# A change to a kernel

A Trainium2 kernel in raw Bass. Each change is traced through the code before it is run; then its result is given, and at the end why.

## The inputs

From the reference program:

~~~python
D_MODEL = 2048
BATCH = 1
SEQ = 256
DEPTH = 2
N_MIXERS = 3
EPS = 1e-6
Q_BLOCK = 128
MLSTM_HEADS = 8
MLSTM_DV = D_MODEL // MLSTM_HEADS
MLSTM_DQK = MLSTM_DV // 2
MLSTM_CHUNK = 128
MLSTM_CONV = 3
MLSTM_QK_CH = 2 * MLSTM_HEADS * MLSTM_DQK
MLSTM_COLS = MLSTM_QK_CH + 2 * MLSTM_HEADS * MLSTM_DV + 4 * MLSTM_HEADS
MLA_HEADS = D_MODEL // 128
MLA_NOPE = 128
MLA_ROPE = 64
MLA_DV = 128
MLA_KV_RANK = 512
ROPE_BASE = 10000.0
MLA_COLS = MLA_HEADS * (MLA_NOPE + MLA_ROPE) + MLA_KV_RANK + MLA_ROPE
DIL_GROUPS = ((128, 1), (512, 4), (2048, 16))
DIL_HEADS = D_MODEL // 256
DIL_DH = 128
DIL_COLS = len(DIL_GROUPS) * 3 * DIL_HEADS * DIL_DH
N_EXPERTS = 16
N_GROUPS = 4
EXPERTS_PER_GROUP = N_EXPERTS // N_GROUPS
TOP_K = 2
D_EXPERT = D_MODEL // 4
kernel_name = "hybrid_mlstm_mla_dilated_moe_encoder"
~~~

The reference program's inputs, by name, type and shape:

~~~text
x: float32 [1, 256, 2048]
norm_mix: float32 [2, 2048]
norm_ffn: float32 [2, 2048]
a_w_in: float32 [1, 2048, 6176]
a_conv_w: float32 [1, 3, 2048]
a_gate_b: float32 [1, 32]
a_out_norm: float32 [1, 2048]
a_w_out: float32 [1, 2048, 2048]
b_w_in: float32 [1, 2048, 3648]
b_kv_norm: float32 [1, 512]
b_w_ukv: float32 [1, 512, 4096]
b_q_norm: float32 [1, 192]
b_k_norm: float32 [1, 192]
b_w_out: float32 [1, 2048, 2048]
c_w_in: float32 [0, 2048, 9216]
c_q_norm: float32 [0, 3, 128]
c_k_norm: float32 [0, 3, 128]
c_w_out: float32 [0, 1024, 2048]
router_w: float32 [2048, 16]
router_b: float32 [16]
moe_w_gate: float32 [2, 16, 2048, 512]
moe_w_up: float32 [2, 16, 2048, 512]
moe_w_down: float32 [2, 16, 512, 2048]
~~~

## The kernel

This version passes the check below. Parts that the changes do not touch are left out, as marked.

~~~python
import concourse.bass as bass
from concourse import mybir
from contextlib import ExitStack
P = 128
D = 2048
SEQ = 256
NT = SEQ // P
DC = D // P
EPS = 1e-6
UNIT_K = 4
UNIT_C = 512
RING = 8
# ... lines 13 to 27 left out
N_EXP = 16
N_GRP = 4
PER_GRP = N_EXP // N_GRP
F = 512
FC = F // P
PAIRS = N_EXP // 2
SLOTS = 64
EXTRA = SEQ // SLOTS - 1
OVER_PAIRS = EXTRA * (N_EXP // 2)
PAIR_UNITS = 24
LAYER_PAIRS = PAIRS + OVER_PAIRS
# ... lines 39 to 54 left out
V_ALL = 132
U_QK = 0
U_V = U_QK + 16
U_O = U_V + 16
U_AOUT = U_O + 16
# ... lines 60 to 65 stand in the diff
U_MOE1 = U_BOUT + 16
PAIR_Q = 2 * DQ_B
# ... lines 68 to 73 stand in the diff
        elif u < U_CKV:
            s = (u - U_MOE0) % WIDE
        elif u < U_MOE1:
            s = (u - U_CKV) % RING
# ... lines 78 to 84 stand in the diff
PLACE, TURN = places()
S_CKV = U_MOE0
S_PAIRS = S_CKV + 4
S_BOUT = S_PAIRS + 5 * (HEADS_B // 2)
S_ALL = S_BOUT + 16
# ... lines 90 to 95 left out
OVER_DVE = (("sel_ready", 1), ("xg_ready", 4), ("a_ready", 2), ("sct_ready", 1), ("x_added", 8), ("y_low", 4))
# ... lines 97 to 102 left out
class Chain:
    def __init__(self, eng, sem, base=0):
        self.eng, self.sem, self.base, self.n = eng, sem, base, 0
    def __call__(self, ins):
        self.n += 1
        ins.then_inc(self.sem, 1)
        self.eng.wait_ge(self.sem, self.base + self.n)
def trunk(nc, w, out):
# ... lines 111 to 117 left out
    with ctx:
# ... lines 119 to 121 left out
        def sem(name):
            if name not in sems:
                sems[name] = ctx.enter_context(nc.semaphore(name))
            return sems[name]
# ... lines 126 to 128 left out
        def at(name, offset, shape, dt=f32):
            return nc.alloc_sbuf_tensor_at(name, shape, dt, offset=offset)
        def sb(name, shape, dt=f32):
# ... lines 132 to 136 left out
            return at(name, offset, shape, dt)
        X = sb("X", [P, NT, D])
        XN = sb("XN", [P, NT, D])
        XTH = sb("XTH", [P, DC, SEQ], f32r)
        over_at = top[0]
        XTL = sb("XTL", [P, DC, SEQ], f32r)
# ... lines 143 to 154 stand in the diff
        VFF = sb("VFF", [P, 2, DC])
        RB = sb("RB", [P, N_EXP])
        SSQ = sb("SSQ", [P, 8])
        FLAG = sb("FLAG", [P, 2], i32)
        SM = sb("SM", [P, 2, 8])
# ... lines 160 to 165 left out
        SSB = sb("SSB", [P, NT, D // UNIT_C])
        PS = ctx.enter_context(nc.psum_tensor("PS", [P, 8, 512], f32))
# ... lines 168 to 171 left out
        area_at = top[0]
        AREA = sb("AREA", [P, AREA_W])
        WGP = [at(f"WG_{n}", area_at + 4 * a, [P, DC, P], f32r) for n, a in (("hi", 4096), ("lo", 6144))]
        WKRP = [at(f"WKR_{n}", area_at + 4 * a, [P, DC, ROPE], f32r) for n, a in (("hi", 10680), ("lo", 11704))]
        CKH = at("CKH", area_at + 4 * 11704, [P, RC, SEQ], f32r)
        CKL = at("CKL", area_at + 4 * 12728, [P, RC, SEQ], f32r)
        def carve(whole, limit, sizes):
            at_, views = 0, {}
            for name, shape in sizes:
# ... lines 181 to 183 left out
                v = whole[:, at_:at_ + n]
# ... lines 185 to 192 left out
        XNF = XN[:, :, :].rearrange("p t d -> p (t d)")
        a_ = carve(AREA, AREA_W, [
            ("QKT", (DC, SEQ)), ("VA", (NT, HEADS_A, VW)), ("R", (SEQ,)), ("COLT", (8, ROW)), ("MP", (8,)),
            ("RSEL", (2, 2 * SEQ)), ("KW", (2, P)), ("CS", (2, VW)), ("Z", (2, SEQ)),
            ("NS", (4, VW)), ("DEN", (8,)), ("DT", (2, SEQ)), ("OGS", (NT, UNIT_C))])
        a_["WG"] = a_["RSEL"][:, 0, :].rearrange("p (c n) -> p c n", c=DC)
        a_["T"] = a_["OGS"]
        HTH = at("HTH", area_at, [P, DC, SEQ], f32r)
        HTL = at("HTL", area_at + 4 * DC * SEQ, [P, NT, HEADS_A // 2, 2 * VW], f32r)
        RS = [at(f"RS_{n}", area_at + 4 * (8808 + SEQ * 2 * n), [P, 2 * SEQ], f32r) for n in range(2)]
        XT0 = at("XT0", over_at, [P, DC, SEQ])
# ... lines 204 to 206 left out
        b_ = carve(AREA, 11704, [
            ("OT", (DC, SEQ)), ("KVP", (2 * NT, UNIT_C)), ("QP", (NT, PAIR_Q)), ("QG", (DQ_B,)), ("KG", (DQ_B,)),
            ("KR", (NT, ROPE)), ("KRT", (NT, ROPE)), ("KRR", (NT, ROPE)), ("SS", (8,)), ("RT", (8,)), ("RN", (8,)),
            ("HB", (3072,))])
        b_.update(carve(AREA, DC * SEQ, [("CKV", (NT, RANK)), ("FREE", (DC, ROPE)), ("T", (2, 512)), ("JUNK", (RANK,))]))
        b_["WKR"] = AREA[:, 9656:10680].rearrange("p (c n) -> p c n", c=DC)
# ... lines 213 to 220 left out
        SQ = XNF[:, 3072:4096]
        m_ = carve(AREA, 9392, [
            ("XT", (DC, SEQ)), ("SEL", (2, P)), ("SELG", (2, P)), ("XG", (DC, P)), ("SIG", (F,)), ("A", (F,)),
            ("AT", (FC, P)), ("GP", (NT, 2)), ("GS", (1,)),
            ("SC", (NT, N_EXP)), ("SR", (NT, N_EXP)), ("MK", (NT, N_EXP)), ("GATE", (NT, N_EXP)),
# ... lines 226 to 231 stand in the diff
        def head_slots(v, g, cols):
            return v[:, :, :].rearrange("p (y s) n -> p s y n", y=2)[:, 2 * g:2 * g + 2, :, cols]
        def pair_slots(v):
            return v.rearrange("p (s y n) -> p s y n", s=2, y=2)
        rows_ = carve(AREA, AREA_W, [("ROWS", (P,)), ("ROWS2", (P,))])
        ROWS, ROWS2 = rows_["ROWS"], rows_["ROWS2"][0:16, :]
        def hb(p, at, shape):
# ... lines 239 to 241 left out
            v = HB[p][:, at:at + n]
# ... lines 243 to 256 left out
        def vec(at, n=1):
            return VEC[:, ds(at, n)]
        def vec4(at):
            return VEC[:, at:at + 4].unsqueeze(2).broadcast_to([P, 4, P])
        def ps4(bank):
            return PS[:, bank, :].rearrange("p (a b) -> p a b", a=4)
        def unit_arrived(eng, u, i=0):
# ... lines 264 to 274 stand in the diff
            return PAIR_Q if S_PAIRS <= s < S_BOUT and (s - S_PAIRS) % 5 < 4 else UNIT_C
        block = ctx.enter_context(nc.Block())
# ... lines 277 to 291 stand in the diff
            def matrix(base, view, blocks, first_col):
                def body(i):
                    for n in range(8):
                        c = first_col + UNIT_C * (2 * i + n // 4)
                        unit(base + n, view[n % 4][:, :, ds(c, UNIT_C)], i)
                if base == 0:
                    body(0)
                    small_loads()
                    base, first_col, blocks = base + 8, first_col + 2 * UNIT_C, blocks - 2
                if blocks == 2:
                    body(0)
                else:
                    with sp.Fori(0, blocks // 2) as i:
                        body(i)
            def k_view(m):
                return m.rearrange("(q k p) c -> q p k c", p=P, k=UNIT_K)
# ... lines 308 to 337 stand in the diff
                sp.dma_start(CON[:, C_TRI:C_ALL], w["consts"][:, C_TRI:C_ALL]).then_inc(sem("tables_loaded"), 16)
                sp.dma_start(RW[:, :, :], w["router_w"].rearrange("(c p) n -> p c n", p=P)).then_inc(sem("router_loaded"), 16)
                sp.dma_start(RB[:, :], w["router_b"].rearrange("(a n) -> a n", a=1).broadcast_to([P, N_EXP]))\
                    .then_inc(sem("router_loaded"), 16)
                sp.wait_ge(sem("wg_zeroed"), 3)
                for d in range(2):
                    for y in range(2):
                        sp.dma_start(GBC[32 * d:32 * d + HEADS_A, y:y + 1],
                                     w["a_gate_b"][0, (2 * d + y) * HEADS_A:(2 * d + y + 1) * HEADS_A]
                                     .rearrange("(h a) -> h a", a=1)).then_inc(sem("gate_bias"), 16)
            for t in range(NT):
                sp.dma_start(X[:, t, :], w["x"][0, t * P:(t + 1) * P, :]).then_inc(sem(f"x_loaded_{t}"), 16)
# ... lines 350 to 354 left out
            for n, (b, k) in enumerate(HEAD_ORDER):
                unit(U_AOUT + n, a_out[k][:, :, ds(UNIT_C * b, UNIT_C)])
            experts(0, U_MOE0)
            b_in = k_view(w["b_w_in"][0])
            sp.dma_start(b_["WKR"], w["b_w_in"][0].rearrange("(c p) n -> p c n", p=P)[:, :, Q_COLS + RANK:])\
                .then_inc(sem("wkr_loaded"), 16)
            for n in range(4):
                unit(U_CKV + n, b_in[n][:, :, Q_COLS:Q_COLS + RANK])
            ukv = w["b_w_ukv"][0].rearrange("(k p) c -> p k c", p=P)
            for i in range(HEADS_B // 2):
                for n in range(4):
                    unit(U_PAIRS + 5 * i + n, b_in[n][:, :, i * PAIR_Q:(i + 1) * PAIR_Q])
                if i == 0:
                    sp.wait_ge(sem("x_final"), 8)
                    sp.dma_start(b_["QG"], w["b_q_norm"].broadcast_to([P, DQ_B])).then_inc(sem("qk_gains"), 16)
                    sp.dma_start(b_["KG"], w["b_k_norm"].broadcast_to([P, DQ_B])).then_inc(sem("qk_gains"), 16)
                unit(U_PAIRS + 5 * i + 4, ukv[:, :, i * UNIT_C:(i + 1) * UNIT_C])
            b_out = k_view(w["b_w_out"][0])
            for n, (b, k) in enumerate(OUT_ORDER):
                unit(U_BOUT + n, b_out[k][:, :, ds(UNIT_C * b, UNIT_C)])
            experts(1, U_MOE1)
            for d in range(4):
                sp.wait_ge(sem("x_final"), 8 + 2 * d + 2)
                cols = slice(UNIT_C * d, UNIT_C * (d + 1))
                sp.dma_start(out.rearrange("b (t p) d -> p (b t) d", p=P)[:, :, cols], X[:, :, cols]).then_inc(sem("stored"), 16)
# ... lines 380 to 387 stand in the diff
            for g in range(4):
                pool.wait_ge(sem("x0_hi"), g + 1)
                o = (slice(None), slice(4 * g, 4 * g + 4), slice(0, P))
                pool.tensor_tensor(XTL[o], XNT[:, g, :, :], XTH[o], ALU.subtract).then_inc(sem("x0_low"), 1)
# ... lines 392 to 396 left out
            for l in range(2):
# ... lines 398 to 409 left out
                flag = pool.value_load(FLAG[0:1, l:l + 1], min_val=0, max_val=1)
                wg, wu = gate_rows(l)
                wd = down_rows(l)
                with pool.If(flag > 0):
# ... lines 414 to 421 stand in the diff
                                pool.dma_start(flat(OV[n % 4]), src).then_inc(sem(f"over_loaded_{l}_{n % 4}"), 16)
        @block.tensor
        def _(pe):
            used = sem("unit_used")
# ... lines 426 to 430 left out
            def three(out, l, r, first, last):
                pe.matmul(out, l[0], r[0], start=first, stop=False)
                pe.matmul(out, l[0], r[1], start=False, stop=False)
                return pe.matmul(out, l[1], r[0], start=False, stop=last)
            def token_unit(s, banks, lhs, k0, first, last, i=0):
                pe.wait_ge(sem("lo_ready"), s + 1 + 8 * i)
                n = width(s)
                for kk in range(UNIT_K):
                    for t in range(NT):
                        part = (HI[s % 2][:, kk, 0:n], LO[PLACE[stream(s)]][:, kk, 0:n])
                        mm = three(PS[:, banks[t], 0:n], lhs(k0 + kk, t), part,
                                   first and kk == 0, last and kk == UNIT_K - 1)
                mm.then_inc(used, 1)
            def XTP(k, t):
                return XTH[:, k, t * P:(t + 1) * P], XTL[:, k, t * P:(t + 1) * P]
            def HTP(k, t):
                g, kk = divmod(k, 4)
                return HTH[:, 2 * g + kk // 2 + 8 * (kk % 2), t * P:(t + 1) * P], HTL[:, t, g, kk * P:(kk + 1) * P]
            def CKT(k, t):
                return CKH[:, k, t * P:(t + 1) * P], CKL[:, k, t * P:(t + 1) * P]
            def router_side(l, free, before):
                def turn(b):
                    for t in range(NT):
                        pe.wait_ge(sem(free), before + 2 * b + t + 1)
                        for k in range(4):
                            c = 4 * b + k
                            last = pe.transpose(PS[:, 4 + t, k * P:(k + 1) * P], X[:, t, c * P:(c + 1) * P], IDENT)
                        last.then_inc(sem("x_turned"), 1)
                def logits(b):
                    for t in range(NT):
                        pe.wait_ge(sem("x_columns"), 8 * l + 2 * b + t + 1)
                        for c in range(4 * b, 4 * b + 4):
                            last = pe.matmul(PS[:, 6 + t, 0:N_EXP], XTF[l][:, c, t * P:(t + 1) * P], RW[:, c, :],
                                             start=(c == 0), stop=(c == DC - 1))
                    return last
                return turn, logits
# ... lines 467 to 472 left out
            for n in range(8):
# ... lines 474 to 478 left out
                for k in range(4):
                    c = 4 * g + k
                    last = pe.transpose(PS[:, n, k * P:(k + 1) * P], X[:, t, c * P:(c + 1) * P], IDENT)
# ... lines 482 to 488 left out
            for b in range(4):
                for n in range(4):
# ... lines 491 to 497 left out
                    for ch in range(4):
                        if b >= 2 and n == 0:
                            pe.wait_ge(sem("qk_free"), 4 * (b - 2) + ch + 1)
                        for kk in range(UNIT_K):
                            k = UNIT_K * n + kk
# ... lines 503 to 505 left out
                    last.then_inc(used, 1)
# ... lines 507 to 532 left out
            for h in range(HEADS_A):
# ... lines 534 to 549 left out
                else:
                    pe.wait_ge(sem("v_free"), 2 * (D // UNIT_C))
# ... lines 552 to 572 left out
                if h % 2 == 0 and h:
                    for t in range(NT):
                        pe.wait_ge(sem("xn_ready"), h - 1 + t)
                        turn_tokens(XN, h // 2 - 1, t, 1 - t)
# ... lines 577 to 582 left out
            def head_unit(k):
                b, n = HEAD_ORDER[k]
                chunks_ready("h", n)
                token_unit(U_AOUT + k, OUT_BANKS[0][b], HTP, UNIT_K * n, n == 0, n == 3)
            turn, logits = router_side(0, "aout_free", 0)
# ... lines 588 to 593 left out
            for t in range(NT):
                pe.wait_ge(sem("xn_ready"), 7 + t)
                turn_tokens(XN, 3, t, 2 + t)
# ... lines 597 to 601 left out
            logits(0)
            turn(1)
            head_unit(9)
            logits(1)
# ... lines 606 to 611 left out
            logits(2)
# ... lines 613 to 615 left out
            logits(3).then_inc(sem("logits"), 1)
            def route(l):
                pe.wait_ge(sem("mask_ready"), l + 1)
                MK = m_["MK"]
# ... lines 620 to 622 left out
                pe.matmul(PS[:, 1, 2 * N_EXP:3 * N_EXP], ONES, MK[:, 0, :], start=True, stop=False)
                pe.matmul(PS[:, 1, 2 * N_EXP:3 * N_EXP], ONES, MK[:, 1, :], start=False, stop=True)\
                    .then_inc(sem("positions"), 1)
            def turn_final(g):
                for t in range(NT):
# ... lines 628 to 633 stand in the diff
                        bank = 2 + g % 2
                        if g >= 2:
                            pe.wait_ge(sem(m + "xg_ready"), 4 * j + g - 1)
                        for k in range(4):
                            c = 4 * g + k
                            for t in range(NT):
                                last = pe.matmul(PS[:, bank, k * P:(k + 1) * P], XN[:, t, c * P:(c + 1) * P],
                                                 m_["SEL"][:, t, :], start=(t == 0), stop=(t == NT - 1))
                        last.then_inc(sem(m + "gathered"), 1)
                def scatter(m, j, d, final=False):
                    pe.wait_ge(sem(m + "y_low"), 4 * j + d + 1)
                    for t in range(NT):
                        if d > 0 and final:
                            pe.wait_ge(sem("x_final"), 8 * l + 2 * d + t - 1)
                        elif d > 0:
                            pe.wait_ge(sem(m + "x_added"), 8 * j + 2 * d + t - 1)
# ... lines 650 to 671 stand in the diff
                        gather(m, j + 1)
                    pe.wait_ge(sem(m + "a_ready"), 2 * j + 2)
                    for c in range(FC):
                        last = pe.transpose(PS[:, 7, c * P:(c + 1) * P], m_["A"][:, c * P:(c + 1) * P], IDENT)
                    last.then_inc(sem(m + "a_turned"), 1)
                    for t in range(NT):
                        pe.transpose(PS[:, 6, t * P:(t + 1) * P], m_["SELG"][:, t, :], IDENT)
                    for t in range(NT):
                        last = pe.matmul(PS[:, 6, SEQ:SEQ + 2], m_["SELG"][:, t, :], m_["GP"][:, t, :],
                                         start=(t == 0), stop=(t == NT - 1))
# ... lines 682 to 697 stand in the diff
                        pe.wait_ge(sem(m + "xg_ready"), 4 * j + 8)
                    if own:
                        for d in range(4):
                            scatter(m, j, d)
                m = "m_"
                pe.wait_ge(sem("xn_ffn"), NT * (l + 1))
                gather(m, LAYER_PAIRS * l)
# ... lines 705 to 720 stand in the diff
                main(PAIRS - 2, False)
                ends = LAYER_PAIRS * l + PAIRS - 1
                with pe.If(flag > 0):
                    for d in range(4):
                        scatter(m, ends, d)
                    with pe.Fori(0, EXTRA) as q:
                        with pe.Fori(0, PAIRS) as i:
# ... lines 728 to 736 stand in the diff
                with pe.Else():
                    for d in range(4):
                        scatter(m, ends, d, True)
                        if l == 0 and d in (1, 2):
                            turn_final(d - 1)
                    pe.drain()
                    for name, per in OVER_PE:
                        pe.sem_inc(sem(m + name), per * OVER_PAIRS)
            route(0)
            experts(0, U_MOE0)
            for n in range(4):
                chunks_ready("n2", n)
                token_unit(S_CKV + n, (0, 1), XTP, UNIT_K * n, n == 0, n == 3)
# ... lines 750 to 752 left out
            for k in range(DC):
                last = three(PS[0:ROPE, 4, 0:SEQ], [v[:, k, :] for v in WKRP], (XTH[:, k, :], XTL[:, k, :]),
                             k == 0, k == DC - 1)
            last.then_inc(sem("krope_done"), 1)
            def q_unit(i, n):
                if n == 0 and i:
                    pe.wait_ge(sem("q_read"), 2 * i)
                token_unit(S_PAIRS + 5 * i + n, (6, 7), XTP, UNIT_K * n, n == 0, n == 3)
# ... lines 761 to 764 left out
            def out_unit(k):
                b, n = OUT_ORDER[k]
                pe.wait_ge(sem("ot_ready"), n + 1)
                token_unit(S_BOUT + k, OUT_BANKS[1][b], XTP, UNIT_K * n, n == 0, n == 3)
# ... lines 769 to 841 left out
            turn, logits = router_side(1, "bout_free", 0)
# ... lines 843 to 867 left out
            logits(3).then_inc(sem("logits"), 1)
# ... lines 869 to 871 left out
        def _(act):
# ... lines 873 to 875 left out
            load(ROWS[V_FFN:V_FFN + 32, :], w["norm_ffn"].rearrange("l (c p) -> (l c) p", p=P)).then_inc(sem("vectors_loaded"), 16)
# ... lines 877 to 879 left out
            def high(s):
# ... lines 881 to 884 left out
                act.activation(HI[s % 2][:, :, 0:n], ring[PLACE[u]][:, :, 0:n], ACT.Copy).then_inc(sem("hi_ready"), 1)
            def first_high(n):
                t, g = divmod(n, 4)
                act.wait_ge(sem("x0_tmp"), n + 1)
                act.activation(XTH[:, 4 * g:4 * g + 4, t * P:(t + 1) * P], XNT[:, n, :, :], ACT.Copy).then_inc(sem("x0_hi"), 1)
# ... lines 890 to 895 left out
            for t in range(NT):
# ... lines 897 to 899 left out
                act.activation(SQUARE, X[:, t, :], ACT.Square, accum_out=SSQ[:, t:t + 1]).then_inc(sem("squares"), 1)
# ... lines 901 to 905 left out
            for u in range(2, U_V + 4):
                high(u)
                if u == 3:
                    act.wait_ge(sem("roots_spread"), 1)
                    act.activation(RSB[:, :], PS[:, 7, 0:SEQ], ACT.Copy).then_inc(sem("roots_copied"), 1)
                if u == 4:
                    act.wait_ge(sem("wg_loaded"), 16)
                    act.wait_ge(sem("wg_zeroed"), 2)
                    for y in range(2):
                        act.activation(gate_types(WGP[0], y), a_["WG"].rearrange("p c (d y h) -> p c d y h", d=2, y=2)[:, :, :, y, :],
                                       ACT.Copy).then_inc(sem("few_hi"), 1)
# ... lines 917 to 956 left out
            def high_heads(g):
                for t in range(NT):
                    act.wait_ge(sem("xt_tmp"), 2 * g + t + 1)
                    act.activation(head_slots(HTH, g, slice(t * P, (t + 1) * P)), pair_slots(a_["T"][:, t, :]), ACT.Copy)\
                        .then_inc(sem("xt_hi"), 1)
            for h in range(HEADS_A):
                u = U_O + 2 * h
                act.wait_ge(sem("k_turned"), h + 1)
                for d in range(2):
                    last = act.activation(a_["KW"][:, d, :], PS[:, 2, d * P:(d + 1) * P], ACT.Copy,
# ... lines 967 to 974 left out
                for d in range(2):
                    last = act.activation(a_["CS"][:, d, 0:DV_A + 1], PS[:, 3 + d, 0:DV_A + 1], ACT.Copy)
# ... lines 977 to 985 left out
                for j in range(4):
                    act.wait_ge(sem("intra_done"), 4 * h + j + 1)
                    act.activation(a_["NS"][:, j, 0:DV_A + 1], PS[:, (5, 2)[j % 2], 0:DV_A + 1], ACT.Copy)\
# ... lines 989 to 997 left out
            def squares(l, free, before, b):
                for t in range(NT):
                    act.wait_ge(sem(free), before + 2 * b + t + 1)
                    xs = (slice(None), t, slice(UNIT_C * b, UNIT_C * (b + 1)))
                    act.activation(XN[xs], X[xs], ACT.Square, accum_out=SSB[:, t, b:b + 1])\
# ... lines 1003 to 1012 left out
            def final_high(g):
                for t in range(NT):
                    n = 2 * g + t
                    act.wait_ge(sem("xt_tmp"), 8 + n + 1)
                    act.activation(XTH[:, 4 * g:4 * g + 4, t * P:(t + 1) * P],
                                   b_["T4"][:, n % 4, :].rearrange("p (a b) -> p a b", a=4), ACT.Copy).then_inc(sem("xt_hi"), 1)
            def experts(l, base):
                act.wait_ge(sem("logits"), l + 1)
                act.wait_ge(sem("ffn_norm"), 2 * l + 1)
                for t in range(NT):
# ... lines 1023 to 1030 stand in the diff
                    act.activation(m_["SIG"], PS[:, 0, :], ACT.Sigmoid).then_inc(sem(m + "sig"), 1)
                    act.wait_ge(sem(m + "a_turned"), j + 1)
                    act.activation(m_["AT"], ps4(7), ACT.Copy).then_inc(sem(m + "at_ready"), 1)
                    for d in range(4):
                        if d < 3:
                            act.wait_ge(sem(m + "y_done"), 3 * j + d + 1)
                        else:
                            products(24)
                        if d == 0:
                            act.wait_ge(sem(m + "sct_ready"), j + 1)
                        act.activation(YH[:, d, :], PS[:, 4 + d, :], ACT.Copy, scale=m_["GS"])\
                            .then_inc(sem(m + "y_ready"), 1)
                with act.Fori(0, PAIRS) as i:
                    pair("m_", i + LAYER_PAIRS * l, lambda n: act.wait_ge(sem("unit_used"), base - len(EARLY) + PAIR_UNITS * i + n))
                flag = act.value_load(FLAG[0:1, l:l + 1], min_val=0, max_val=1)
                with act.If(flag > 0):
                    with act.Fori(0, EXTRA) as q:
                        with act.Fori(0, PAIRS) as i:
                            j = q * PAIRS + i
                            pair("m_", j + PAIRS + LAYER_PAIRS * l,
                                 lambda n: act.wait_ge(sem(f"over_free_{l}"), 4 + PAIR_UNITS * j + n))
                with act.Else():
                    act.drain()
                    for name, per in OVER_ACT:
                        act.sem_inc(sem("m_" + name), per * OVER_PAIRS)
            experts(0, U_MOE0)
# ... lines 1057 to 1062 left out
            act.activation(WKRP[0][:, :, :], b_["WKR"], ACT.Copy).then_inc(sem("few_hi"), 1)
# ... lines 1064 to 1072 left out
            act.wait_ge(sem("unit_used"), U_CKV + 4)
            act.wait_ge(sem("ffn_norm"), 2)
            for t in range(NT):
                act.activation(b_["CKV"][:, t, :], PS[:, t, :], ACT.Copy, scale=RST[:, t:t + 1]).then_inc(sem("ckv_copied"), 1)
            high(S_PAIRS + 1)
            act.wait_ge(sem("krope_done"), 1)
            act.activation(KRX, PS[0:ROPE, 4, 0:SEQ], ACT.Copy).then_inc(sem("krope_copied"), 1)
# ... lines 1080 to 1082 left out
            for t in range(NT):
                last = act.activation(b_["KR"][:, t, :], PS[:, 4, t * ROPE:(t + 1) * ROPE], ACT.Copy, scale=RST[:, t:t + 1])
            last.then_inc(sem("krope_copied"), 1)
            high(S_PAIRS + 2)
            for t in range(NT):
                act.wait_ge(sem("ckt_tmp"), t + 1)
                act.activation(CKH[:, :, t * P:(t + 1) * P], b_["T"][:, t, :].rearrange("p (a b) -> p a b", a=4), ACT.Copy)\
                    .then_inc(sem("ckt_hi"), 1)
            def q_copy(i):
# ... lines 1092 to 1094 left out
                for t in range(NT):
                    act.activation(b_["QP"][:, t, :], PS[:, 6 + t, 0:PAIR_Q], ACT.Copy,
                                   scale=RST[:, t:t + 1]).then_inc(sem("q_read"), 1)
            def kv_copy(i):
                act.wait_ge(sem("unit_used"), U_PAIRS + 5 * i + 5)
                for t in range(NT):
                    act.activation(b_["KVP"][:, 2 * (i % 2) + t, :], PS[:, 4 + t, :], ACT.Copy).then_inc(sem("kv_read"), 1)
# ... lines 1102 to 1104 left out
            def heads_copy(i):
                for p in range(2):
                    act.wait_ge(sem("nope_turned"), 2 * i + p + 1)
                    act.activation(QKN[p], PS[:, 2 * p, :], ACT.Copy).then_inc(sem("nope_ready"), 1)
                act.wait_ge(sem("rope_turned"), i + 1)
                act.activation(QKR, PS[:, 1, :], ACT.Copy).then_inc(sem("rope_ready"), 1)
# ... lines 1111 to 1121 left out
            def o_copy(i):
                for p in range(2):
                    h = 2 * i + p
                    act.wait_ge(sem("o_done"), h + 1)
                    act.activation(b_["OT"][:, h, :], PS[:, 2 * p, 0:SEQ], ACT.Copy).then_inc(sem("o_copied"), 1)
            def out_high(g):
                act.wait_ge(sem("o_copied"), 4 * g + 4)
                act.activation(XTH[:, 4 * g:4 * g + 4, :], b_["OT"][:, 4 * g:4 * g + 4, :], ACT.Copy).then_inc(sem("ot_hi"), 1)
# ... lines 1130 to 1177 left out
        def _(dve):
# ... lines 1179 to 1406 left out
            def route(l):
                SC, SR, MK, GATE, KEY = (m_[n] for n in ("SC", "SR", "MK", "GATE", "KEY"))
                G1, G2, G3, G4, G5, G6 = (m_[f"G{n}"] for n in range(1, 7))
# ... lines 1410 to 1422 left out
                link(red(G3, G1.rearrange("p (a i) -> p a i", i=4), AX.X, ALU.add))
                link(ts(G4, G3, 1.5, None, ALU.is_lt))
                link(tt(G5, G4, SR.rearrange("p t e -> p (t e)"), ALU.mult))
                link(red(G6[:, 0:8], G5.rearrange("p (a i) -> p a i", i=4), AX.X, ALU.add))
# ... lines 1427 to 1434 left out
                link(red(G6[:, 8:16], G1[:, 0:32].rearrange("p (a i) -> p a i", i=4), AX.X, ALU.add))
# ... lines 1436 to 1440 left out
                link(red(G5[:, 0:2], GATE, AX.X, ALU.add))
# ... lines 1442 to 1445 left out
                red(G5[:, 4:5], PS[:, 1, NT * N_EXP:3 * N_EXP], AX.X, ALU.max)
# ... lines 1447 to 1450 left out
            def experts(l):
                SEL, SELG, KEY, GATE = m_["SEL"], m_["SELG"], m_["KEY"], m_["GATE"]
                def select(m, j, i, first):
                    for t in range(NT):
                        for e in range(2):
                            last = ts(SEL[:, t, SLOTS * e:SLOTS * (e + 1)], CON[:, ds(C_IOTA + first, SLOTS)],
                                      KEY[:, t, ds(2 * i + e, 1)], None, ALU.is_equal)
                    last.then_inc(sem(m + "sel_ready"), 1)
                def select_again(m, j, i, first):
                    for t in range(NT):
                        for e in range(2):
                            ts(SELG[:, t, SLOTS * e:SLOTS * (e + 1)], CON[:, ds(C_IOTA + first, SLOTS)],
                               KEY[:, t, ds(2 * i + e, 1)], None, ALU.is_equal)
                    dve.tensor_copy(m_["GP"], GATE[:, :, ds(2 * i, 2)])
                def add_block(m, j, d, counted):
                    for t in range(NT):
                        dve.wait_ge(sem(m + "scattered"), 8 * j + 2 * d + t + 1)
                        xs = X[:, t, d * UNIT_C:(d + 1) * UNIT_C]
# ... lines 1469 to 1472 left out
                def gathered(m, j):
                    for g in range(4):
                        dve.wait_ge(sem(m + "gathered"), 4 * j + g + 1)
                        tt(m_["XG"][:, 4 * g:4 * g + 4, :], ps4(2 + g % 2),
                           VFF[:, l, 4 * g:4 * g + 4].unsqueeze(2).broadcast_to([P, 4, P]), ALU.mult)\
                            .then_inc(sem(m + "xg_ready"), 1)
                def pair(m, j, following, prev, own, i, first):
                    select_again(m, j, i, first)
                    if following:
                        select(m, j + 1, i + 1, first)
                    if prev:
                        added(m, j - 1)
# ... lines 1485 to 1491 stand in the diff
                    for e in range(2):
                        dve.tensor_copy(m_["GS"][64 * e:64 * e + 64, :], PS[64 * e:64 * e + 64, 6, SEQ + e:SEQ + e + 1])
                    dve.tensor_copy(SCT[:, :], PS[:, 6, 0:SEQ]).then_inc(sem(m + "sct_ready"), 1)
                    for d in range(4):
                        dve.wait_ge(sem(m + "y_ready"), 4 * j + d + 1)
                        stt(YL[:, d, :], PS[:, 4 + d, :], m_["GS"], YH[:, d, :], ALU.mult, ALU.subtract)\
                            .then_inc(sem(m + "y_low"), 1)
                    if own:
                        added(m, j)
                m = "m_"
                first = LAYER_PAIRS * l
                dve.wait_ge(sem("gains_loaded"), 16)
                select(m, first, 0, 0)
                gathered(m, first)
                pair(m, first, True, False, False, 0, 0)
                with dve.Fori(1, PAIRS - 1) as i:
                    pair(m, i + first, True, True, False, i, 0)
                flag = dve.value_load(FLAG[0:1, l:l + 1], min_val=0, max_val=1)
                pair(m, PAIRS - 1 + first, False, True, False, PAIRS - 1, 0)
                ends = PAIRS - 1 + first
                with dve.If(flag > 0):
                    added(m, ends)
                    dve.drain().then_inc(sem(f"over_free_{l}"), 4)
                    with dve.Fori(0, EXTRA) as q:
                        with dve.Fori(0, PAIRS) as i:
                            j = q * PAIRS + i + PAIRS + LAYER_PAIRS * l
                            first = (q + 1) * SLOTS
                            select(m, j, i, first)
                            gathered(m, j)
                            pair(m, j, False, False, True, i, first)
# ... lines 1522 to 1527 left out
                with dve.Else():
# ... lines 1529 to 1538 left out
                    for name, per in OVER_DVE:
                        dve.sem_inc(sem(m + name), per * OVER_PAIRS)
# ... lines 1541 to 1738 left out
~~~

## The check

Each version is built for the chip and then run in the instruction-level simulator with its race detector on. The run must end, and the outputs must be finite and agree with the reference within bounds. A version can fail by a data race, a semaphore race, a deadlock, NaN or inf, wrong values, a read of memory that it has not written, or a refusal by the build. The simulator fills memory that was never written with NaN and refuses most reads of bytes that still belong to an earlier tile.

## Change 1, to the kernel above

~~~diff
--- before.py
+++ after.py
@@ -60,6 +60,7 @@
 U_MOE0 = U_AOUT + 16
 WIDE = RING + 4
 EARLY = range(RING, RING + 4)
+HALVES = 4
 U_CKV = U_MOE0 + PAIRS * PAIR_UNITS - len(EARLY)
 U_PAIRS = U_CKV + 4
 U_BOUT = U_PAIRS + 5 * (HEADS_B // 2)
@@ -68,6 +69,10 @@
 U_ALL = U_MOE1 + PAIRS * PAIR_UNITS - len(EARLY)
 def places():
     slots, turns, held = [], [], [0] * WIDE
+    def expert(u):
+        return U_MOE0 <= u < U_CKV or u >= U_MOE1
+    def split(u):
+        return any(end - HALVES <= u < end for end in (U_CKV, U_ALL))
     for u in range(U_ALL):
         if u < U_MOE0:
             s = u % RING
@@ -78,7 +83,8 @@
         else:
             k = (u - U_MOE1) % WIDE
             s = (k + U_MOE1 - U_CKV) % RING if k < RING else k
-        held[s] += 1
+        if not expert(u) or s % 2 == 0 or split(u):
+            held[s] += 1
         slots.append(s)
         turns.append(held[s])
     return slots, turns
@@ -143,12 +149,18 @@
         HI = [sb(f"HI{s}", [P, UNIT_K, UNIT_C], f32r) for s in range(2)]
         OV = [at(f"OV{s}", over_at + s * UNIT_K * UNIT_C * 4, [P, UNIT_K, UNIT_C]) for s in range(4)]
         HIN = OV[2:4]
+        OVER_DOUBLE = [at(f"OVD{s}", over_at + 2 * s * UNIT_K * UNIT_C * 4, [P, 2, UNIT_K, UNIT_C]) for s in range(2)]
+        WIDE_DOUBLE = at("WIDED", over_at - 2 * UNIT_K * UNIT_C * 4, [P, 2, UNIT_K, UNIT_C])
+        DOUBLE = {}
         ring, LO = [], []
         for s in range(RING):
             here = top[0]
+            if s % 2 == 0:
+                DOUBLE[s] = at(f"DOUBLE{s}", here, [P, 2, UNIT_K, UNIT_C])
             ring.append(sb(f"ring{s}", [P, UNIT_K, UNIT_C]))
             LO.append(at(f"LO{s}", here, [P, UNIT_K, UNIT_C], f32r))
         ring += [at(f"WIDE{s}", over_at - (2 - s) * UNIT_K * UNIT_C * 4, [P, UNIT_K, UNIT_C]) for s in range(2)] + OV[0:2]
+        DOUBLE[RING], DOUBLE[RING + 2] = WIDE_DOUBLE, OVER_DOUBLE[0]
         CON = sb("CON", [P, C_ALL])
         VEC = sb("VEC", [P, V_ALL])
         RW = sb("RW", [P, DC, N_EXP])
@@ -226,6 +238,7 @@
             ("KEY", (NT, N_EXP)), ("G1", (NT * 4 * N_EXP,)), ("G2", (NT * 4 * N_EXP,)),
             ("G3", (NT * N_EXP,)), ("G4", (NT * N_EXP,)), ("G5", (NT * N_EXP,)), ("G6", (NT * N_EXP,))])
         EARLY_AT = [at(f"EARLY{s}", area_at + 4 * (9664 + 2048 * s), [P, UNIT_K, UNIT_C]) for s in range(2)] + HIN
+        EARLY_DOUBLE = [at("EARLYD", area_at + 4 * 9664, [P, 2, UNIT_K, UNIT_C]), OVER_DOUBLE[1]]
         YH, YL = (at(f"Y_{n}", area_at + 4 * a, [P, 4, UNIT_C], f32r) for n, a in (("hi", 0), ("lo", 2048)))
         SCT = at("SCT", area_at + 4 * 9392, [P, SEQ], f32r)
         XTF = (XT0, m_["XT"])
@@ -264,11 +277,25 @@
             eng.wait_ge(sem(f"unit_loaded_{PLACE[u]}"), 16 * TURN[u] + 16 * (PAIR_UNITS // WIDE) * i)
         def flat(v):
             return v[:, :, :].rearrange("p k c -> p (k c)")
+        def flat4(v):
+            return v[:, :, :, :].rearrange("p h k c -> p (h k c)")
+        def in_double(u):
+            return DOUBLE[PLACE[u] // 2 * 2][:, PLACE[u] % 2, :, :]
         def gate_rows(layer):
-            return (w[n][layer].rearrange("e (q p k) f -> e q p (k f)", p=P, k=UNIT_K)
+            return (w[n][layer].rearrange("e (q p k) f -> e q p (k f)", p=P, k=2 * UNIT_K)
                     for n in ("moe_w_gate", "moe_w_up"))
         def down_rows(layer):
-            return w["moe_w_down"][layer].rearrange("e (c p) d -> e c p d", p=P)
+            return w["moe_w_down"][layer].rearrange("e (c p k) d -> e c p (k d)", p=P, k=2)
+        def half(v, k):
+            return v[:, UNIT_K * UNIT_C * k:UNIT_K * UNIT_C * (k + 1)]
+        def expert_sources(wg, wu, wd, i):
+            for q in range(2):
+                for m in (wg, wu):
+                    for e in range(2):
+                        yield m[2 * i + e, q]
+            for c in range(2):
+                for e in range(2):
+                    yield wd[2 * i + e, c]
         def stream(s):
             return s if s < S_CKV else s - S_CKV + U_CKV
         def width(s):
@@ -277,15 +304,9 @@
         @block.sync
         def _(sp):
             used = sem("unit_used")
-            def unit(u, src, i=0, per=8):
-                base = max(b for b in (0, U_MOE0, U_CKV, U_MOE1) if b <= u)
-                wide = base in (U_MOE0, U_MOE1) and u - base >= RING
-                if wide and u - base < WIDE:
-                    sp.wait_ge(used, base)
-                    if base == U_MOE0 and PLACE[u] >= RING + 2:
-                        sp.wait_ge(sem("logits"), 1)
-                elif u >= RING:
-                    sp.wait_ge(used, u - (WIDE if wide else RING) + 1 + per * i)
+            def unit(u, src, i=0):
+                if u >= RING:
+                    sp.wait_ge(used, u - RING + 1 + 8 * i)
                 slot = ring[PLACE[u]]
                 sp.dma_start(flat(slot) if len(src.shape) == 2 else slot[:, :, 0:src.shape[-1]], src)\
                     .then_inc(sem(f"unit_loaded_{PLACE[u]}"), 16)
@@ -308,30 +329,43 @@
             def experts(layer, base):
                 wg, wu = gate_rows(layer)
                 wd = down_rows(layer)
-                def sources(i):
-                    for q in range(4):
-                        for m in (wg, wu):
-                            for e in range(2):
-                                yield m[2 * i + e, q]
-                    for c in range(FC):
-                        for e in range(2):
-                            yield wd[2 * i + e, c]
-                first = list(sources(0))
+                def double(u, src, i=0):
+                    if u - base >= WIDE:
+                        sp.wait_ge(used, u - WIDE + 2 + PAIR_UNITS * i)
+                    elif u - base >= RING:
+                        sp.wait_ge(used, base)
+                        if layer == 0 and PLACE[u] >= RING + 2:
+                            sp.wait_ge(sem("logits"), 1)
+                    else:
+                        sp.wait_ge(used, u - RING + 2)
+                    sp.dma_start(flat4(DOUBLE[PLACE[u]]), src).then_inc(sem(f"unit_loaded_{PLACE[u]}"), 16)
+                first = list(expert_sources(wg, wu, wd, 0))
                 if layer == 0:
                     sp.wait_ge(sem("xt_ready"), 8)
                 else:
                     sp.wait_ge(sem("ot_ready"), 4)
+                sp.dma_start(flat4(EARLY_DOUBLE[0]), first[EARLY[0] // 2]).then_inc(sem("early_loaded_0"), 16)
+                for n, src in enumerate(first):
+                    if 2 * n == EARLY[2]:
+                        sp.wait_ge(used, base)
+                        sp.dma_start(flat4(EARLY_DOUBLE[1]), src).then_inc(sem("early_loaded_1"), 16)
+                    elif 2 * n not in EARLY:
+                        double(base + 2 * n - (len(EARLY) if 2 * n > EARLY[-1] else 0), src)
+                later = base - len(EARLY) + PAIR_UNITS
+                with sp.Fori(0, PAIRS - 2) as i:
+                    for n, src in enumerate(expert_sources(wg, wu, wd, i + 1)):
+                        double(later + 2 * n, src, i)
+                later += PAIR_UNITS * (PAIRS - 2)
+                last = list(expert_sources(wg, wu, wd, PAIRS - 1))
+                for n, src in enumerate(last[:-2]):
+                    double(later + 2 * n, src)
+                u = later + PAIR_UNITS - HALVES
                 for k in range(2):
-                    sp.dma_start(flat(EARLY_AT[k]), first[EARLY[k]]).then_inc(sem("early_loaded_0"), 16)
-                for n, src in enumerate(first):
-                    if n in EARLY[2:4]:
-                        sp.wait_ge(used, base)
-                        sp.dma_start(flat(EARLY_AT[n - EARLY[0]]), src).then_inc(sem("early_loaded_1"), 16)
-                    elif n not in EARLY:
-                        unit(base + n - (len(EARLY) if n > EARLY[-1] else 0), src)
-                with sp.Fori(0, PAIRS - 1) as i:
-                    for n, src in enumerate(sources(i + 1)):
-                        unit(base - len(EARLY) + PAIR_UNITS + n, src, i, PAIR_UNITS)
+                    for e in range(2):
+                        if k == 0:
+                            sp.wait_ge(used, u + 2 * e - WIDE + 2)
+                        sp.dma_start(DOUBLE[PLACE[u + 2 * e]][:, k, :, :].rearrange("p k c -> p (k c)"), half(last[-2 + e], k))\
+                            .then_inc(sem(f"unit_loaded_{PLACE[u + 2 * e + k]}"), 16)
             def small_loads():
                 sp.dma_start(a_["WG"], w["a_w_in"][0].rearrange("(c p) n -> p c n", p=P)[:, :, QK_CH + 2 * D:])\
                     .then_inc(sem("wg_loaded"), 16)
@@ -380,8 +414,8 @@
             sp.wait_ge(sem("stored"), 16 * 4)
         @block.gpsimd
         def _(pool):
-            pool.dma_start(VFF[:, :, :].rearrange("p l (q k) -> p l q k", k=UNIT_K),
-                           w["norm_ffn"].rearrange("l (q p k) -> p l q k", p=P, k=UNIT_K)).then_inc(sem("gains_loaded"), 16)
+            pool.dma_start(VFF[:, :, :].rearrange("p l (q k) -> p l q k", k=2 * UNIT_K),
+                           w["norm_ffn"].rearrange("l (q p k) -> p l q k", p=P, k=2 * UNIT_K)).then_inc(sem("gains_loaded"), 16)
             for part in WGP:
                 pool.memset(part[:, :, :].bitcast(f32), 0.0).then_inc(sem("wg_zeroed"), 1)
             pool.memset(GBC[:, :], 0.0).then_inc(sem("wg_zeroed"), 1)
@@ -414,8 +448,8 @@
                     with pool.Fori(0, EXTRA) as q:
                         with pool.Fori(0, PAIRS) as i:
                             j = q * PAIRS + i
-                            srcs = [m[2 * i + e, k] for k in range(4) for m in (wg, wu) for e in range(2)]
-                            srcs += [wd[2 * i + e, c] for c in range(FC) for e in range(2)]
+                            whole = list(expert_sources(wg, wu, wd, i))
+                            srcs = [half(whole[2 * b + e], k) for b in range(PAIR_UNITS // 4) for k in range(2) for e in range(2)]
                             for n, src in enumerate(srcs):
                                 pool.wait_ge(sem(f"over_free_{l}"), j * PAIR_UNITS + n + 1)
                                 pool.sem_inc(sem("over_turns"), 1)
@@ -628,6 +662,8 @@
                     pe.wait_ge(sem("x_final"), 2 * g + t + 1)
                     turn_tokens(X, g, t, N2_BANKS[g] + t)
             def experts(l, base):
+                def order(n):
+                    return n // 4 * 4 + 2 * (n % 2) + n // 2 % 2
                 def gather(m, j):
                     pe.wait_ge(sem(m + "sel_ready"), j + 1)
                     for g in range(4):
@@ -650,22 +686,28 @@
                         pe.matmul(PS[:, 2 + t, :], SCT[:, t * P:(t + 1) * P], YH[:, d, :], start=True, stop=False)
                         pe.matmul(PS[:, 2 + t, :], SCT[:, t * P:(t + 1) * P], YL[:, d, :], start=False, stop=True)\
                             .then_inc(sem(m + "scattered"), 1)
-                def pair(m, j, arrived, slot, consumed, following, prev, own, uncounted=()):
+                def pair(m, j, arrived, slot, consumed, whole, following, prev, own, uncounted=()):
+                    def finished(mm, n):
+                        if not whole:
+                            mm.then_inc(consumed, 1)
+                        elif n % 2 and n not in uncounted:
+                            mm.then_inc(consumed, 2)
                     pe.wait_ge(sem(m + "xg_ready"), 4 * j + 4)
-                    for q in range(4):
+                    for q in range(2):
                         for up in range(2):
-                            for e in range(2):
-                                arrived(4 * q + 2 * up + e)
-                            for kk in range(UNIT_K):
-                                k = UNIT_K * q + kk
-                                for e in range(2):
-                                    n = 4 * q + 2 * up + e
-                                    last = pe.matmul(PS[64 * e:64 * e + 64, up, :], m_["XG"][:, k, 64 * e:64 * e + 64],
-                                                     slot(n)[:, kk, :], start=(k == 0), stop=(k == DC - 1))
-                                    if kk == UNIT_K - 1 and n not in uncounted:
-                                        last.then_inc(consumed, 1)
-                            if up == 0 and prev:
-                                scatter(m, j - 1, q)
+                            for k in range(2):
+                                units = [8 * q + 4 * up + 2 * e + k for e in range(2)]
+                                for n in units:
+                                    arrived(n)
+                                for kk in range(UNIT_K):
+                                    c = 8 * q + UNIT_K * k + kk
+                                    for e in range(2):
+                                        last = pe.matmul(PS[64 * e:64 * e + 64, up, :], m_["XG"][:, c, 64 * e:64 * e + 64],
+                                                         slot(units[e])[:, kk, :], start=(c == 0), stop=(c == DC - 1))
+                                        if kk == UNIT_K - 1:
+                                            finished(last, units[e])
+                                if k == 0 and prev:
+                                    scatter(m, j - 1, 2 * q + up)
                     if following:
                         if prev:
                             pe.wait_ge(sem(m + "x_added"), 8 * j)
@@ -682,16 +724,17 @@
                     last.then_inc(sem(m + "sel_turned"), 1)
                     pe.wait_ge(sem(m + "at_ready"), j + 1)
                     for c in range(FC):
-                        for e in range(2):
-                            arrived(16 + 2 * c + e)
+                        units = [16 + 4 * (c // 2) + 2 * e + c % 2 for e in range(2)]
+                        for n in units:
+                            arrived(n)
                         for d in range(4):
                             if c == 0 and d == 2:
                                 pe.wait_ge(sem(m + "sct_ready"), j + 1)
                             for e in range(2):
                                 last = pe.matmul(PS[64 * e:64 * e + 64, 4 + d, :], m_["AT"][:, c, 64 * e:64 * e + 64],
-                                                 slot(16 + 2 * c + e)[:, d, :], start=(c == 0), stop=(c == FC - 1))
+                                                 slot(units[e])[:, d, :], start=(c == 0), stop=(c == FC - 1))
                                 if d == 3:
-                                    last.then_inc(consumed, 1)
+                                    finished(last, units[e])
                             if c == FC - 1 and d < 3:
                                 last.then_inc(sem(m + "y_done"), 1)
                     if following:
@@ -705,16 +748,22 @@
                 def place(n):
                     return base + n - (len(EARLY) if n > EARLY[-1] else 0)
                 def first_arrived(n):
-                    if n in EARLY:
-                        pe.wait_ge(sem(f"early_loaded_{(n - EARLY[0]) // 2}"), 32 * (l + 1))
+                    if n % 2:
+                        pass
+                    elif n in EARLY:
+                        pe.wait_ge(sem(f"early_loaded_{(n - EARLY[0]) // 2}"), 16 * (l + 1))
                     else:
                         unit_arrived(pe, place(n))
                 pair(m, LAYER_PAIRS * l, first_arrived,
-                     lambda n: EARLY_AT[n - EARLY[0]] if n in EARLY else ring[PLACE[place(n)]], used, True, False, False, EARLY)
+                     lambda n: EARLY_DOUBLE[(n - EARLY[0]) // 2][:, n % 2, :, :] if n in EARLY else in_double(place(n)),
+                     used, True, True, False, False, EARLY)
                 later = base - len(EARLY) + PAIR_UNITS
                 def main(i, following):
-                    pair(m, i + 1 + LAYER_PAIRS * l, lambda n: unit_arrived(pe, later + n, i),
-                         lambda n: ring[PLACE[later + n]], used, following, True, False)
+                    def arrived(n):
+                        if n % 2 == 0 or (not following and n >= PAIR_UNITS - HALVES):
+                            unit_arrived(pe, later + n if following else later + PAIR_UNITS * i + n, i if following else 0)
+                    pair(m, i + 1 + LAYER_PAIRS * l, arrived,
+                         lambda n: in_double(later + n), used, True, following, True, False)
                 with pe.Fori(0, PAIRS - 2) as i:
                     main(i, True)
                 flag = pe.value_load(FLAG[0:1, l:l + 1], min_val=0, max_val=1)
@@ -728,9 +777,9 @@
                             j = q * PAIRS + i
                             gather(m, j + PAIRS + LAYER_PAIRS * l)
                             pair(m, j + PAIRS + LAYER_PAIRS * l,
-                                 lambda n: pe.wait_ge(sem(f"over_loaded_{l}_{n % 4}"),
-                                                      16 * (PAIR_UNITS // 4) * j + 16 * (n // 4 + 1)),
-                                 lambda n: OV[n % 4], sem(f"over_free_{l}"), False, False, True)
+                                 lambda n: pe.wait_ge(sem(f"over_loaded_{l}_{order(n) % 4}"),
+                                                      16 * (PAIR_UNITS // 4) * j + 16 * (order(n) // 4 + 1)),
+                                 lambda n: OV[order(n) % 4], sem(f"over_free_{l}"), False, False, False, True)
                     if l == 0:
                         turn_final(0)
                         turn_final(1)
@@ -1023,8 +1072,8 @@
                     act.activation(m_["SC"][:, t, :], PS[:, 6 + t, 0:N_EXP], ACT.Sigmoid, scale=SSQ[:, 6 + t:7 + t])\
                         .then_inc(sem("scores"), 1)
                 for t in range(NT):
-                    act.activation(XN[:, t, :].rearrange("p (q k j) -> p q k j", q=4, k=UNIT_K),
-                                   X[:, t, :].rearrange("p (q j k) -> p q k j", q=4, k=UNIT_K), ACT.Copy,
+                    act.activation(XN[:, t, :].rearrange("p (q k j) -> p q k j", q=2, k=2 * UNIT_K),
+                                   X[:, t, :].rearrange("p (q j k) -> p q k j", q=2, k=2 * UNIT_K), ACT.Copy,
                                    scale=SSQ[:, 6 + t:7 + t]).then_inc(sem("xn_ffn"), 1)
                 def pair(m, j, products):
                     products(16)
@@ -1485,7 +1534,8 @@
                     dve.wait_ge(sem(m + "sig"), j + 1)
                     tt(m_["SIG"], PS[:, 0, :], m_["SIG"], ALU.mult).then_inc(sem(m + "a_ready"), 1)
                     dve.wait_ge(sem(m + "a_ready"), 2 * j + 1)
-                    tt(m_["A"], PS[:, 1, :], m_["SIG"], ALU.mult).then_inc(sem(m + "a_ready"), 1)
+                    tt(m_["A"].rearrange("p (c k j) -> p c j k", c=2, k=2), PS[:, 1, :].rearrange("p (c j k) -> p c j k", c=2, k=2),
+                       m_["SIG"].rearrange("p (c j k) -> p c j k", c=2, k=2), ALU.mult).then_inc(sem(m + "a_ready"), 1)
                     if following:
                         gathered(m, j + 1)
                     dve.wait_ge(sem(m + "sel_turned"), j + 1)
~~~

### Trace

1. Hunks in order.
- `HALVES = 4`; `places()` no longer counts an odd-slot expert unit in `held`, except the last four units before `U_CKV` and `U_ALL`.
- New aliases `DOUBLE[s]`, `WIDE_DOUBLE`, `OVER_DOUBLE`, `EARLY_DOUBLE`, each over two adjacent 8 KiB slots.
- `gate_rows` packs 8 rows per partition, `down_rows` 2; `half`, `expert_sources` (12 doubles per pair).
- SP: `unit` loses its wide branch; `experts` loads doubles, and the last two doubles as four halves.
- Pool: `VFF` layout with k=8; overflow `srcs` become halves.
- PE: `order`, `finished`, new unit numbering, scatter position, arrival waits.
- ACT: `XN` permutation with q=2, k=8. DVE: `A` written permuted.

2. Constants. U_MOE0=64, U_CKV=64+192-4=252. The reference has 16 MLA heads; HEADS_B is left out, and 16 gives U_PAIRS=256, U_BOUT=296, U_MOE1=312, U_ALL=500. For layer 1, (312-252)%8=4, so slot parity follows unit parity in both layers, and `PLACE[u] // 2 * 2` names the right double.

3. Space and aliases. No `sb` call is added. `WIDE_DOUBLE` starts at over_at-16384, the address of WIDE0; `OVER_DOUBLE[0]` covers OV0-1, `[1]` OV2-3 (HIN); `EARLYD` covers EARLY0-1. `DOUBLE[s]` needs `ring{s+1}` directly behind `ring{s}`; the body of `sb` is left out, and a slot is 8192 bytes. PE reads expert weights only through `in_double` and `EARLY_DOUBLE`, the names that the DMAs write. Pool writes `OV`, PE reads `OV`. Names match.

4. Gate and up layout. Row = 1024q+8p+k'. ACT writes XN column 1024q+128k'+j from X column 1024q+8j+k'. Chunk c=8q+k' therefore holds row 1024q+8j+k' on partition j, and `VFF` column 8q+k' on partition p holds the gain of that row. PE uses `c = 8 * q + UNIT_K * k + kk` with half k, row kk, so k'=4k+kk. Unit `8 * q + 4 * up + 2 * e + k` lies in double 4q+2up+e, the yield order of `expert_sources`. Consistent.

5. Down layout. Row f=256c'+2p+k. DVE writes A column 256c+128k+j from source column 256c+2j+k; the output has free dims (2,128,2) with steps (256,1,128), one PSUM input only. Chunk 2c'+k of `AT` then holds f=256c'+2j+k. Unit `16 + 4 * (c // 2) + 2 * e + c % 2` is double 8+2c'+e, half c%2, whose 2048 elements are one row of D, read as `[:, d, :]`. This agrees.

6. Arrival counts. Before unit 64 slots 0-7 hold 8 each. Layer 0 offsets 0-19 are pair 0. TURN[64]=9: one double DMA on `unit_loaded_0`, 144. Even slots get two doubles per pair, matching `16 * (PAIR_UNITS // WIDE) * i`. The last pair passes the absolute unit 84+24*6+n with i=0; its slot equals that of `later + n`, as 144 is a multiple of 12. Split units 248-251 have slots 4,5,6,7; the halves signal `PLACE[u + 2 * e + k]`, one DMA each, and TURN[249]=9 is the first increment of slot 5 since its eighth. PE waits on all four (`n >= 20`, not following). Unit 257 on slot 5 gets TURN 10, as SP increments. Layer 1 splits 496-499 into slots 8-11; slot 9 had no counted unit before, TURN=1, one DMA. `early_loaded_*` takes one DMA per layer, wait 16(l+1). Counts close.

7. Does `finished` keep `unit_used` aligned? Odd units finish in the order 1,3,5,7,…,15,17,19,21,23, each +2, so the count base'+n+1 marks double n//2 read. Pair 0 skips 9 and 11: 20 increments, as before. SP's `u - WIDE + 2` for even u requires units u-12 and u-11 consumed: u=76 waits 66, reached after unit 1's last matmul; the Trainium skill, "TensorE: Matmul & The Clock Gate", states that matmuls complete in program order, so unit 0's reads are done too. For u=64, `u - RING + 2`=58 covers slots of units 56 and 57. In layer 1, u=312 waits 306 and writes slots 4,5, last used by 304, 305. The halves wait 238 and 240 at k=0 on the same queue as k=1. Unit 252 waits 245, met at 246; slot 0 last held 244-245; unit 253 waits 246; unit 256 waits 249, met at 250, after 248-249 are read.

8. Can a wait for an odd value, crossed by a +2 step, be met by different increments? Waits 245, 247 and 249 are each crossed by exactly one matmul's increment, in an in-order stream from one engine. ACT's `products(16)` and `products(24)` wait even values reached after units 15 and 23, the last gate/up and last down matmuls. The Trainium skill's overview, "Trainium Kernel Development and Optimization", says compute semaphores increment by 1; it does not say what a build does with 2, so `then_inc(consumed, 2)` stays an open risk, not a finding.

9. Two increments on one instruction? `finished` at d==3 and `y_done` at `d < 3` fall on different matmuls. Even units get no increment.

10. Deadlock? Pair j, q=1 needs doubles 4-7, whose loads wait for units 12 back: the down doubles 10, 11 of pair j-1 and doubles 0, 1 of pair j, all finished before q=1. Down double 8 (n=16) needs n=4,5, done in q=0, up=1. Layer 0's u=74 waits `logits`, posted before `route(0)`. `sp.wait_ge(used, base)` for EARLY_DOUBLE[1] comes after `double(70)`, which waits the same 64. Scatter index `2 * q + up` runs 0,1,2,3 in order, on banks 2-3 while groups stay open in banks 0-1; its `y_low` and `x_added` waits depend only on pair j-1. No cycle appears.

11. PSUM groups. Bank `up`, partitions 64e onward, `start=(c == 0)`, `stop=(c == 15)`; each e owns two quadrants. c runs 0-7 in q=0 and 8-15 in q=1 for each bank. One start per region.

12. Overflow path. `srcs[4b+2k+e]` is half k of double 2b+e. PE unit n=4b+2e+k gives `order(n)`=4b+2k+e. PE finishes in the order (k, e), which is `srcs` order, so `over_free` counts free OV slots in the sequence Pool waits for; the four OV slots cycle six times per pair, matching `PAIR_UNITS // 4`.

13. Reuse across names. A double DMA over `ring`/`LO` bytes follows the `used` waits of step 7; LO reads by PE are counted in `token_unit`. ACT's `high` reads precede `lo_ready`, whose producing lines are left out. Later `ring` loads follow PE reads of `DOUBLE` through the same semaphore. DMA shapes: [128, 4096] fp32 with a contiguous 16 KiB row; the `VFF` DMA has runs of 8 elements, half as many descriptors as before.

14. Weighing. Layouts, arrival counts and reuse waits all agree by hand, and no fault follows from the printed lines. The riskiest new access is the double load into slots whose odd half is read last; `sp.wait_ge(used, u - WIDE + 2 + PAIR_UNITS * i)` together with `mm.then_inc(consumed, 2)` on the odd unit closes it. Remaining risks are a refusal or semaphore complaint over the +2 increment and padding in the unseen `sb`. The forecast is a pass.

Verdict before the run: it passes the check (chance of passing: 80 in 100).

### Result

The version passed the check. It also gave the right result on a Trainium2 chip.

## Why change 1 passed

A near version read memory that it had not written, or went out of bounds:

~~~text
RuntimeError: Attempt to read data for sbuf tensor ring0_63 (id: 20) accessed memory that's potentially conflicting with
  - DOUBLE0_62 (line 136, 
~~~

From that version to this one (the hunks that bear on the fault; 3 others are left out):

~~~diff
--- before.py
+++ after.py
@@ -157,5 +157,5 @@
             here = top[0]
             if s % 2 == 0:
-                DOUBLE[s] = at(f"DOUBLE{s}", here, [P, 2 * UNIT_K * UNIT_C])
+                DOUBLE[s] = at(f"DOUBLE{s}", here, [P, 2, UNIT_K, UNIT_C])
             ring.append(sb(f"ring{s}", [P, UNIT_K, UNIT_C]))
             LO.append(at(f"LO{s}", here, [P, UNIT_K, UNIT_C], f32r))
@@ -278,4 +278,8 @@
         def flat(v):
             return v[:, :, :].rearrange("p k c -> p (k c)")
+        def flat4(v):
+            return v[:, :, :, :].rearrange("p h k c -> p (h k c)")
+        def in_double(u):
+            return DOUBLE[PLACE[u] // 2 * 2][:, PLACE[u] % 2, :, :]
         def gate_rows(layer):
             return (w[n][layer].rearrange("e (q p k) f -> e q p (k f)", p=P, k=2 * UNIT_K)
@@ -335,5 +339,5 @@
                     else:
                         sp.wait_ge(used, u - RING + 2)
-                    sp.dma_start(DOUBLE[PLACE[u]][:, :], src).then_inc(sem(f"unit_loaded_{PLACE[u]}"), 16)
+                    sp.dma_start(flat4(DOUBLE[PLACE[u]]), src).then_inc(sem(f"unit_loaded_{PLACE[u]}"), 16)
                 first = list(expert_sources(wg, wu, wd, 0))
                 if layer == 0:
@@ -361,5 +365,5 @@
                         if k == 0:
                             sp.wait_ge(used, u + 2 * e - WIDE + 2)
-                        sp.dma_start(flat(ring[PLACE[u + 2 * e + k]]), half(last[-2 + e], k))\
+                        sp.dma_start(DOUBLE[PLACE[u + 2 * e]][:, k, :, :].rearrange("p k c -> p (k c)"), half(last[-2 + e], k))\
                             .then_inc(sem(f"unit_loaded_{PLACE[u + 2 * e + k]}"), 16)
             def small_loads():
@@ -752,5 +756,6 @@
                         unit_arrived(pe, place(n))
                 pair(m, LAYER_PAIRS * l, first_arrived,
-                     lambda n: EARLY_AT[n - EARLY[0]] if n in EARLY else ring[PLACE[place(n)]], used, True, True, False, False, EARLY)
+                     lambda n: EARLY_DOUBLE[(n - EARLY[0]) // 2][:, n % 2, :, :] if n in EARLY else in_double(place(n)),
+                     used, True, True, False, False, EARLY)
                 later = base - len(EARLY) + PAIR_UNITS
                 def main(i, following):
@@ -759,5 +764,5 @@
                             unit_arrived(pe, later + n if following else later + PAIR_UNITS * i + n, i if following else 0)
                     pair(m, i + 1 + LAYER_PAIRS * l, arrived,
-                         lambda n: ring[PLACE[later + n]], used, True, following, True, False)
+                         lambda n: in_double(later + n), used, True, following, True, False)
                 with pe.Fori(0, PAIRS - 2) as i:
                     main(i, True)
~~~

The weak point is aliasing: `DOUBLE0` starts at the address of `ring0` and, if `sb` adds no padding, also covers `ring1`. The deciding rule is the simulator's, stated in the check and reported by the message as a conflict: most reads are refused while the bytes still belong to an earlier tile.

In the near version SP wrote `DOUBLE[PLACE[u]][:, :]`, while PE read `ring[PLACE[place(n)]]`. Unit 64 has slot 0, so its DMA fills `DOUBLE0` and the matmul then reads `ring0_63`, in conflict with `DOUBLE0_62`. The message does not name the instruction; it is likely the first gate matmul of pair 0, layer 0.

This version keeps writer and reader under one name. `in_double` returns `DOUBLE[PLACE[u] // 2 * 2][:, PLACE[u] % 2, :, :]`, and both main-path `pair` calls use it, with `EARLY_DOUBLE` for the early units of pair 0; the overflow call reads `OV`, which Pool writes. The last four halves are now also written through `DOUBLE[PLACE[u + 2 * e]][:, k, :, :]`. Before change 1 the `ring` reads were safe because `unit` wrote `ring[PLACE[u]]` itself; that still covers ACT's `high`.

The two names address the same bytes, so the near fault is likely the checker's only; a chip run of it is not shown (not run).

The Trainium skill, "Trainium Kernel Development and Optimization", says compute semaphores increment by 1, yet `mm.then_inc(consumed, 2)` built and gave the right result on the chip.

The trace in hindsight. Step 3 decided it by matching read names to written names; step 7 closed slot reuse.

Step 6 is false in "splits 496-499 into slots 8-11; slot 9 ... TURN=1". There k = 184 % 12 = 4 to 7, so `(k + 60) % 8` gives slots 0-3. TURN[497] is 17 (8 + 8 + 1), which SP's increments match.

Step 9's "Even units get no increment" fails in the overflow path, where `if not whole` adds 1 for every unit.

The result settles the +2 increment. It does not settle slot adjacency in `sb`, since expert weights are written and read under the same `DOUBLE` name and would agree across a gap too. Steps 2, 3 and 13 rested on left-out lines (`HEADS_B`, `sb`, `lo_ready`). No run shows whether the overflow branch was taken.

To carry over. When a change merges loads through a new tensor placed over existing slots, list every reader of those bytes and check that it reads under the name of their last writer, special-cased first and last trips included. Recompute the slot map and arrival counts for each layer separately when the map carries an offset.
